# A change to a kernel

A Trainium2 kernel in raw Bass. Each change is traced through the code before it is run; then its result is given, and at the end why.

## The inputs

From the reference program:

~~~python
D_MODEL = 1024
BATCH = 1
SEQ = 512
DEPTH = 2
CTX_LEN = 256
GRID_W = 64
POOL_WINDOWS = (2, 4, 8, 16)
POOL_GROUPS = len(POOL_WINDOWS)
POOL_GROUP_DIM = D_MODEL // 8
POOL_DIM = POOL_GROUPS * POOL_GROUP_DIM
MLA_HEADS = 8
QK_NOPE = 64
QK_ROPE = 32
V_DIM = 64
Q_LORA = D_MODEL // 4
KV_LORA = D_MODEL // 8
QK_DIM = QK_NOPE + QK_ROPE
KV_OFF = POOL_DIM + Q_LORA
MIX_IN = POOL_DIM + Q_LORA + KV_LORA + QK_ROPE
MIX_OUT = POOL_DIM + MLA_HEADS * V_DIM
ROPE_THETA = 10000.0
Q_BLOCK = 128
CONV_WIDTH = 31
N_EXPERTS = 16
EXPERT_FF = D_MODEL
CAPACITY_FACTOR = 2
EPS = 1e-6
N_EVEN = (DEPTH + 1) // 2
N_ODD = DEPTH // 2
kernel_name = "hybrid_pool_mla_conformer_ecmoe_dit"
_drawn_inputs = setup_inputs
def setup_inputs(seed: int = 0) -> dict:
    key = jax.random.key(seed)
    ks = jax.random.split(key, 32)
    nrm = lambda k, shape, s: jax.random.normal(k, shape, jnp.float32) * s
    D, L = D_MODEL, DEPTH
    return {
        "x": nrm(ks[0], (BATCH, SEQ, D), 1.0),
        "c": nrm(ks[1], (BATCH, D), 1.0),
        "ctx": nrm(ks[2], (BATCH, CTX_LEN, D), 1.0),
        "c_ctx": nrm(ks[3], (D,), 1.0),
        "ada_w": nrm(ks[4], (L, D, 6 * D), 0.5 * D ** -0.5),
        "ada_b": nrm(ks[5], (L, 6 * D), 0.02),
        "norm1_g": 1.0 + nrm(ks[6], (L, D), 0.02),
        "norm2_g": 1.0 + nrm(ks[7], (L, D), 0.02),
        "mix_w_in": nrm(ks[8], (N_EVEN, D, MIX_IN), D ** -0.5),
        "pool_w": nrm(ks[9], (N_EVEN, POOL_GROUPS, POOL_GROUP_DIM, POOL_GROUP_DIM), POOL_GROUP_DIM ** -0.5),
        "pool_scale": 1.0 + nrm(ks[10], (N_EVEN, POOL_DIM), 0.1),
        "q_norm_g": 1.0 + nrm(ks[11], (N_EVEN, Q_LORA), 0.02),
        "kv_norm_g": 1.0 + nrm(ks[12], (N_EVEN, KV_LORA), 0.02),
        "w_uq": nrm(ks[13], (N_EVEN, Q_LORA, MLA_HEADS * QK_DIM), Q_LORA ** -0.5),
        "w_ukv": nrm(ks[14], (N_EVEN, KV_LORA, MLA_HEADS * (QK_NOPE + V_DIM)), KV_LORA ** -0.5),
        "mix_w_out": nrm(ks[15], (N_EVEN, MIX_OUT, D), MIX_OUT ** -0.5),
        "conv_w_pw1": nrm(ks[16], (N_ODD, D, 2 * D), D ** -0.5),
        "conv_b_pw1": nrm(ks[17], (N_ODD, 2 * D), 0.02),
        "conv_w_dw": nrm(ks[18], (N_ODD, CONV_WIDTH, D), CONV_WIDTH ** -0.5),
        "conv_b_dw": nrm(ks[19], (N_ODD, D), 0.02),
        "conv_ln_g": 1.0 + nrm(ks[20], (N_ODD, D), 0.02),
        "conv_ln_b": nrm(ks[21], (N_ODD, D), 0.02),
        "conv_w_pw2": nrm(ks[22], (N_ODD, D, D), D ** -0.5),
        "conv_b_pw2": nrm(ks[23], (N_ODD, D), 0.02),
        "router_w": nrm(ks[24], (L, D, N_EXPERTS), D ** -0.5),
        "exp_wg": nrm(ks[25], (L, N_EXPERTS, D, EXPERT_FF), D ** -0.5),
        "exp_wu": nrm(ks[26], (L, N_EXPERTS, D, EXPERT_FF), D ** -0.5),
        "exp_wd": nrm(ks[27], (L, N_EXPERTS, EXPERT_FF, D), EXPERT_FF ** -0.5),
        "final_g": 1.0 + nrm(ks[28], (D,), 0.02),
    }
def setup_inputs(seed=0):
    import zlib
    import numpy as np
    out = dict(_drawn_inputs(seed))
    spreads = {}
    factors = {'ctx': 6.266,
     'c_ctx': 2.984,
     'norm1_g': 8.0,
     'norm2_g': 6.322,
     'q_norm_g': 8.0,
     'kv_norm_g': 8.0,
     'conv_b_pw1': 28.027,
     'conv_b_dw': 26.583,
     'conv_ln_g': 37.239,
     'conv_ln_b': 53.746,
     'conv_b_pw2': 28.82,
     'final_g': 7.479}
    for name, (base, spread) in spreads.items():
        noise = np.random.default_rng([zlib.crc32(name.encode()), seed]).standard_normal(out[name].shape)
        drawn = base * np.exp(spread * noise) if base else spread * noise
        out[name] = __import__('jax').numpy.asarray(drawn.astype(out[name].dtype))
    for name, factor in factors.items():
        out[name] = (out[name] * factor).astype(out[name].dtype)
    return out
~~~

## The kernel

This version passes the check below. Parts that the changes do not touch are left out, as marked.

~~~python
import concourse.bass as bass
import numpy as np
from concourse import mybir
from contextlib import ExitStack
D = 1024
N = 512
NCTX = 256
T = N // 128
CT = NCTX // 128
KT = T + CT
K8 = D // 128
HEADS = 8
# ... lines 13 to 26 left out
HALO = CONVW // 2
EXPERTS = 16
PAIRS = EXPERTS // 2
# ... lines 30 to 35 left out
VEC_ROWS = 2 * K8 + 4 + 2 + 1
# ... lines 37 to 39 left out
LAT_ORDER = [4, 5, 0, 1, 2, 3]
# ... lines 41 to 48 left out
def conv_tables():
# ... lines 50 to 52 left out
    def rows(at):
        turn = angle * ((at[:, None] * wave) % 128)
        return np.cos(turn), np.sin(turn)
    tab = np.zeros((128, TAB_WORDS))
    for i, (w, t) in enumerate(WINDOW_PARTS):
        first, size = WINDOWS[w]
        at = t * 128 + np.arange(128) - (first - HALO)
        c, s = rows(at)
        inside = (at >= 0) & (at < size + 2 * HALO)
        tab[:, i * 128:(i + 1) * 128] = np.where(is_sin, s, c) * inside[:, None]
    c, s = rows(np.arange(WIN_ROWS))
    weight = np.where((wave == 0) | (wave == 64), 1.0, 2.0)[:, None] / 128
    tab[:, TAB_INV:TAB_INV + WIN_ROWS] = weight * c.T
    tab[:, TAB_INV + WIN_ROWS:TAB_SPEC] = weight * np.where(is_sin[:, None], s.T, -s.T)
    c, s = rows(np.arange(CONVW))
    tab[0:CONVW, TAB_SPEC:TAB_SPEC + 128] = np.where(is_sin, s, c)
    tab[0:CONVW, TAB_SPEC + 128:TAB_WORDS] = np.where(is_sin, c, s)
    return tab.astype(np.float32)
# ... lines 71 to 81 stand in the diff
    o += [("band", (0,), "V"), ("band", (1,), "V"), ("poolw", (0,), "S"), ("poolw", (1,), "S"),
          ("band", (2,), "V"), ("band", (3,), "V"), ("poolw", (2,), "S"), ("poolw", (3,), "S")]
    o += [("value", (k,), "VS"[k % 2]) for k in range(KT)]
    for s in range(2, EARLY):
        o += conditioning(s)
    return o
def product_and_route(kind):
    o = []
    for t in range(T):
        o += [(kind, (t, 0), "V")]
        if t == T - 1:
            o += [("affT", (0,), "S")]
        if t:
            o += [("hT", (t - 1, 0), "V"), ("hT", (t - 1, 1), "S")]
# ... lines 96 to 100 left out
    o += [("hT", (T - 1, 0), "V"), ("hT", (T - 1, 1), "S"), ("logit", (T - 1,), "V")]
    o += [("affT", (1,), "V")]
    ada, sel = (conditioning(EARLY + LATE + (kind == "pw2"))[i:i + 2] for i in (0, 2))
# ... lines 104 to 106 left out
def conv_items():
    def pair(kind, i):
        return [(kind, (i, 0), "V"), (kind, (i, 1), "V")]
    def turn(t):
        return [("h1T", (t, 0), "V"), ("h1T", (t, 1), "S")]
    def swish(w):
        return [("lnT", (w, 0), "S"), ("lnT", (w, 1), "S")]
    def glu(t, n):
        return ("pwg", (t, n), "V"), ("pwa", (t, n), "V")
    spec = [("spec", (i, h), "S") for i in range(2) for h in range(2)]
# ... lines 117 to 121 left out
    for t in (1, 2):
        g, a = glu(t, 0)
        o += [g] + pair("fwd", t - 1) + [a] + pair("inv", t - 1)
        g, a = glu(t, 1)
        o += [g, a] + swish(t - 1)
    g, a = glu(3, 0)
    o += [g] + pair("fwd", 2) + [a] + pair("inv", 2)
    g, a = glu(3, 1)
    o += [g] + pair("fwd", 3) + swish(2) + [a] + pair("inv", 3) + pair("fwd", 4)
    o += [("pw2", (0, 0), "V")] + swish(3) + pair("inv", 4) + pair("fwd", 5)
    o += [("pw2", (0, 1), "V")] + pair("inv", 5) + swish(4) + [("pw2", (1, 0), "V")] + swish(5)
    return o + product_and_route("pw2")[3:]
# ... lines 134 to 140 stand in the diff
def bank_of(n):
    start = max(s for s in (0, len(L0), IN_L1) if s <= n)
    return (n - start) % NB, n - NB if n - NB >= start else None
def drains(engine, through):
    return sum(e == engine for _, _, e in ITEMS[:through + 1])
SPARE = ((SLOTS, SLOTS + 1, SLOTS + 2), (15, 16, 17))
SPARED = SPARE[0] + SPARE[1]
FIRST_LOADS = (0, 1, 6, 2, 3, 7, 4, 5, 8)
ORDER = ([("ada", b) for b in range(4)] + [("mixin", 0), ("mixin", 1), ("band", 0)]
         + [("ada", b) for b in range(4, 2 * EARLY)] + [("late", 0), ("late", 1), ("mixout", 0), ("mixout", 1)]
         + [("ada", b) for b in range(2 * SECTIONS - 4, 2 * SECTIONS - 2)]
         + [("moe0", n) for n in range(12 * PAIRS) if n not in SPARED]
         + [("pw1", q) for q in range(4)] + [("pw2", 0), ("pw2", 1)]
         + [("ada", b) for b in range(2 * SECTIONS - 2, 2 * SECTIONS)]
         + [("moe1", n) for n in range(12 * PAIRS) if n not in SPARED])
GRANULE = {name: g for g, name in enumerate(ORDER)}
G_MIXIN, G_BAND, G_MIXOUT, G_PW1, G_PW2 = (GRANULE[(name, 0)] for name in ("mixin", "band", "mixout", "pw1", "pw2"))
MOE_GRANULES = 12 * PAIRS
def by_quarters(j, q):
    return isinstance(j, int) and ((j == 0 and q < 2) or j == PAIRS - 1)
# ... lines 161 to 164 left out
def last_use(g):
    name, i = ORDER[g]
    if name == "ada":
        return place(int(i >= 2 * SECTIONS - 2), "ada", i)
    if name == "pw1":
        return place(1, ("pwg", "pwa")[i % 2], T - 1, i // 2)
    return {"mixin": place(0, "zpool", T - 1), "band": place(0, "poolw", 3), "mixout": place(0, "mix", T - 1, i),
            "pw2": place(1, "pw2", T - 1, i)}[name]
class Chain:
    def __init__(self, eng, sem):
        self.eng, self.sem, self.n = eng, sem, 0
    def __call__(self, ins):
        self.n += 1
        ins.then_inc(self.sem, 1)
        self.eng.wait_ge(self.sem, self.n)
def build(nc, x_in, c_in, ctx_in, cctx_in, ada_w, ada_b, norm1_g, norm2_g, mix_w_in, pool_w, pool_scale,
          q_norm_g, kv_norm_g, w_uq, w_ukv, mix_w_out, pw1, b_pw1, w_dw, b_dw, ln_g, ln_b, pw2, b_pw2,
          router_w, exp_wg, exp_wu, exp_wd, final_g, small_tab, rope_tab, band_tab, out):
# ... lines 183 to 187 left out
    with stack:
        def sb(name, shape):
            return stack.enter_context(nc.sbuf_tensor(name, shape, fp32))
        def sem(name):
            return stack.enter_context(nc.semaphore(name))
# ... lines 193 to 201 left out
        ada_bias = sb("ada_bias", [128, 2, 6, K8])
        ng = sb("ng", [128, 2, 2, K8])
        cols = sb("cols", [128, 2, 6, 2, K8])
        amp = sb("amp", [128, 2, 2, 2, K8])
        router = sb("router", [128, 2, K8, EXPERTS])
# ... lines 207 to 212 left out
        vecT = sb("vecT", [128, VEC_ROWS])
# ... lines 214 to 224 left out
        def carver(at):
            here = [at]
            def cut(*shape):
                words = 1
                for s in shape:
# ... lines 230 to 232 left out
                assert here[0] <= ARENA, here[0]
                if len(shape) == 2:
                    v = v.rearrange("p (a b) -> p a b", a=shape[0])
                if len(shape) == 3:
                    v = v.rearrange("p (a b c) -> p a b c", a=shape[0], b=shape[1])
                return v
            return cut
        cut = carver(0)
# ... lines 241 to 258 left out
        vec_rows = exps_flat[:, 1280:1408]
# ... lines 260 to 269 left out
        assert T * N + 2 * LROW <= T * KT * 128
# ... lines 271 to 273 left out
        cut = carver(0)
# ... lines 275 to 284 left out
        assert spare[0].offset + SLOT_WORDS <= arena[:, ROUTE:].offset
        cut = carver(ROUTE)
# ... lines 287 to 289 left out
        gate_col = cut(PAIRS)
        token_col = cut(PAIRS)
        cut = carver(0)
# ... lines 293 to 301 left out
        assert token_row.offset + CAP <= token_iota.offset
        cut = carver(0)
# ... lines 304 to 309 left out
        ln_stats = cut(2, 6)
        ln_mv = cut(2)
        ln_ms = cut(1)
        ln_rstd = cut(1)
        assert ln_rstd.offset + 1 <= arena[:, ROUTE:].offset
        assert pw1_rows.offset >= spare[0].offset
        dw_rows = ada_rows[:, :, :].rearrange("p a b -> p (a b)")
        bias_row = y_win[:, 1, :]
        best_at = stack.enter_context(nc.sbuf_tensor("best_at", [128, CAP], mybir.dt.uint32))
        token_at = stack.enter_context(nc.sbuf_tensor("token_at", [128, PAIRS], mybir.dt.uint32))
        xs_rows = [xn[:, i, :] for i in range(2)]
        gates_dram = [[nc.dram_tensor(f"gates{l}{s}", (D,), fp32, kind="Internal").ap() for s in (2, 5)]
# ... lines 322 to 327 stand in the diff
        ctx_arrived = [sem(f"ctx_arrived{t}") for t in range(CT)]
        modulated_v, modulated_s = sem("modulated_v"), sem("modulated_s")
        slot_in = [sem(f"slot_in{q}") for q in range(SLOTS)]
        spare_in = [sem(f"spare_in{i}") for i in range(3)]
        moe_used = sem("moe_used")
        ones_set, cond_ready, filled, drained_v, drained_s = map(
            sem, ("ones_set", "cond_ready", "filled", "drained_v", "drained_s"))
        drained = {"V": drained_v, "S": drained_s}
        v_chain, p_chain = sem("v_chain"), sem("p_chain")
        ssq_ready, rstd_ready, xn_ready, x_updated = map(sem, ("ssq_ready", "rstd_ready", "xn_ready", "x_updated"))
        cols_ready, gates_saved, g1_in, g2_in = map(sem, ("cols_ready", "gates_saved", "g1_in", "g2_in"))
        late_filled, late_rows, late_turned, late_summed, late_added, section_summed = map(
            sem, ("late_filled", "late_rows", "late_turned", "late_summed", "late_added", "section_summed"))
        lat_ssq_ready, lat_rstd_ready = sem("lat_ssq_ready"), sem("lat_rstd_ready")
        q_staged, k_staged, v_staged, q_projected, k_projected, q_nope_done, k_nope_done, q_rope_done = map(
            sem, ("q_staged", "k_staged", "v_staged", "q_projected", "k_projected", "q_nope_done", "k_nope_done",
                  "q_rope_done"))
        max_step, scores_ready, bias_ready, exp_done, recip_done, exp_scaled, pT_ready, pT_drained, o_ready, o_done = map(
            sem, ("max_step", "scores_ready", "bias_ready", "exp_done", "recip_done", "exp_scaled", "pT_ready",
                  "pT_drained", "o_ready", "o_done"))
        odd_keys_set = sem("odd_keys_set")
        aff_exp_done, aff_ready, slots_ready = map(sem, ("aff_exp_done", "aff_ready", "slots_ready"))
        shift_ready, ranked = sem("shift_ready"), sem("ranked")
        xn_saved, iota_set, hot_built, xs_filled, xs_drained_v, xs_drained_s = map(
            sem, ("xn_saved", "iota_set", "hot_built", "xs_filled", "xs_drained_v", "xs_drained_s"))
        rows_in = [sem(f"rows_in{i}") for i in range(2)]
        silu_done, act_done, aT_filled, aT_drained_v, aT_drained_s, y_done, scat_filled, scat_added = map(
            sem, ("silu_done", "act_done", "aT_filled", "aT_drained_v", "aT_drained_s", "y_done", "scat_filled",
                  "scat_added"))
        tables_in, sig_done, ln_stats_done, ln_rstd_done, ln_ready, bias_in, bias_added = map(
            sem, ("tables_in", "sig_done", "ln_stats_done", "ln_rstd_done", "ln_ready", "bias_in", "bias_added"))
        final_in, out_ready, out_done = sem("final_in"), sem("out_ready"), sem("out_done")
        block = stack.enter_context(nc.Block())
        NORM = {("n1", 0): 0, "ctx": 4, ("n2", 0): 6, ("n1", 1): 10, ("n2", 1): 14, "final": 18}
        def column(v):
            return v.rearrange("(p k) -> p k", k=K8)
# ... lines 364 to 366 left out
        def _(sp):
            sp.dma_start(cond_raw[:, 0, :], column(c_in[0, :])).then_inc(cond_in, 16)
            sp.dma_start(cond_raw[:, 1, :], column(cctx_in)).then_inc(cond_in, 16)
            sp.dma_start(ident, small_tab[:, 0:128]).then_inc(consts_in, 16)
# ... lines 371 to 380 left out
            def load(g, parts):
                assert len(parts) == 1 + (g in TWO_DMAS)
                if g >= SLOTS:
                    slot_free(g)
                for dst, src in parts:
                    sp.dma_start(dst, src).then_inc(slot_in[g % SLOTS], 16)
            def load_ada(b):
                g = GRANULE[("ada", b)]
                l, s = divmod(b // 2, SECTIONS // 2)
                load(g, [(slot(g).rearrange("p (k n) -> p k n", k=K8), ada_blocks(l)[s, b % 2, :, :, :])])
            def ada_blocks(l):
# ... lines 392 to 404 stand in the diff
                load(g, [(slot(g)[:, 0:4 * MIX_IN].rearrange("p (k n) -> p k n", k=4),
                          mix_w_in[0, :, :].rearrange("(p h k) n -> p h k n", h=2, k=4)[:, h, :, :])])
            sp.dma_start(rope_q, rope_tab[:, 0:N]).then_inc(attn_w_in, 16)
            sp.dma_start(rope_k.rearrange("p a t r -> p (a t r)"), rope_tab[:, N:N + 2 * T * ROPE])\
# ... lines 409 to 417 stand in the diff
                slot_free(G_LATE + b)
                sp.dma_start(late_slot(b), ada_blocks(0)[EARLY, b, :, :, :]).then_inc(slot_in[(G_LATE + b) % SLOTS], 16)
            def load_granule(l, j, q, dst, arrived):
                w = (exp_wg, exp_wu, exp_wd)[q // 4]
                src = w[l, :, :, :].rearrange("(g e) (p k) n -> g p e (k n)", e=2, k=K8)
                if by_quarters(j, q):
                    sp.dma_start(dst.rearrange("p (e n) -> p e n", e=2),
                                 src[j, :, :, 2 * D * (q % 4):2 * D * (q % 4 + 1)]).then_inc(arrived, 16)
                    return
                rows = src[j, :, q % 2, 4 * D * (q // 2 % 2):4 * D * (q // 2 % 2 + 1)]
                if dst is not None:
                    sp.dma_start(dst, rows).then_inc(arrived, 16)
                    return
                sp.dma_start(spare_parts[0], rows[:, 0:2 * D]).then_inc(arrived, 16)
                for i in range(2):
                    sp.dma_start(spare_parts[1 + i], rows[:, (2 + i) * D:(3 + i) * D]).then_inc(arrived, 16)
            def spare_free(l, i):
                if i == 0 and l == 0:
                    sp.wait_ge(o_done, HEADS)
                elif i == 0:
                    sp.wait_ge(drained_v, drains("V", place(1, "inv", len(WINDOWS) - 1, 1)))
                elif i == 1:
                    sp.wait_ge(filled, place(l, "logit", T - 1) + 1)
                else:
# ... lines 442 to 447 stand in the diff
                g = GRANULE[(f"moe{l}", n)]
                slot_free(g)
                load_granule(l, n // 12, n % 12, slot(g), slot_in[g % SLOTS])
            def load_first_pairs(l):
                for n in FIRST_LOADS:
                    if n in SPARE[0]:
                        spare_free(l, SPARE[0].index(n))
                        load_spare(l, n, SPARE[0].index(n))
                    else:
                        load_slot(l, n)
                for n in range(len(FIRST_LOADS), 24):
# ... lines 459 to 482 left out
            for b in range(2 * (EARLY + LATE), 2 * SECTIONS - 2):
                load_ada(b)
            load_first_pairs(0)
            with sp.Fori(2, PAIRS - 1, 1) as j:
                load_pair(0, j)
            for n in range(12 * (PAIRS - 1), MOE_GRANULES):
# ... lines 489 to 505 left out
            for b in range(2 * SECTIONS - 2, 2 * SECTIONS):
                load_ada(b)
            load_first_pairs(1)
            with sp.Fori(2, PAIRS - 1, 1) as j:
                load_pair(1, j)
            for n in range(12 * (PAIRS - 1), MOE_GRANULES):
# ... lines 512 to 517 left out
        def _(pe):
# ... lines 519 to 522 left out
            def drained_through(n, engines="VS"):
                for e in engines:
                    if drains(e, n):
                        pe.wait_ge(drained[e], drains(e, n))
# ... lines 527 to 542 left out
                    last = nc.tensor.matmul(PS[:, bank_of(n)[0], :], catT[:, k, t * 128:(t + 1) * 128], w,
                                            start=k == 0, stop=k == K8 - 1)
                return last
            def keep_warm(count):
                for _ in range(count):
                    nc.tensor.matmul(PS[:, 7, :], ones[:, :], x[:, 0, 0:N], start=True, stop=True)
            def fill(n):
                l = n >= IN_L1
                kind, args, _ = ITEMS[n]
                bank, before = bank_of(n)
                if before is not None:
                    e = ITEMS[before][2]
# ... lines 555 to 575 stand in the diff
                            last = transpose(B[:, t * 128:(t + 1) * 128], xn[:, t, args[0]::K8])
                    else:
                        for i in range(4):
                            last = transpose(B[:, i * 128:(i + 1) * 128],
                                             ctx_x[:, i % 2, 2 * args[0] + i // 2::K8])
                elif kind in ("zlat", "zpool"):
                    t = args[0]
                    for modulated in (modulated_v, modulated_s):
                        pe.wait_ge(modulated, 2 if t < T else 1)
                    a, b = (0, POOL) if kind == "zpool" else (POOL, MIX_IN) if t < T else (POOL + QL, MIX_IN)
                    for k in range(K8):
                        if k % 4 == 0:
                            wait_granule(G_MIXIN + k // 4)
                        w = slot(G_MIXIN + k // 4)[:, (k % 4) * MIX_IN + a:(k % 4) * MIX_IN + b]
                        h = hT[:, k, t * 128:(t + 1) * 128] if t < T else hcT[:, k, (t - T) * 128:(t - T + 1) * 128]
                        last = nc.tensor.matmul(B[:, 0:b - a], h, w, start=k == 0, stop=k == K8 - 1)
# ... lines 592 to 597 stand in the diff
                            transpose(B[:, i * 128:(i + 1) * 128], row[:, i * 128:(i + 1) * 128])
                    transpose(B[:, 256:384], row[:, QL:QL + KVL])
                    last = transpose(B[0:64, 384:512], row[:, QL + KVL:LROW])
                elif kind == "band":
                    g = args[0]
                    drained_through(place(0, "zpool", T - 1), "S")
                    if g == 0:
                        wait_granule(G_BAND)
                    bands = slot(G_BAND)[:, 0:20 * 128].rearrange("p (g b n) -> p g b n", g=4, b=5)
                    for o in range(T):
                        near = [i for i in (o - 1, o, o + 1) if 0 <= i < T]
                        for i in near:
# ... lines 610 to 612 left out
                elif kind == "poolw":
                    g = args[0]
                    pe.wait_ge(drained_v, drains("V", place(0, "band", g)))
                    w = slot(G_BAND)[:, 20 * 128:24 * 128].rearrange("p (g n) -> p g n", g=4)
                    last = nc.tensor.matmul(B, w[:, g, :], diffT[:, g % 2, :], start=True, stop=True)
                elif kind == "value":
                    kt = args[0]
                    drained_through(place(0, "latT", 3), "S")
# ... lines 621 to 640 left out
                elif kind == "logit":
                    t = args[0]
                    drained_through(place(l, "hT", t, 1))
                    for k in range(K8):
                        last = nc.tensor.matmul(B[:, 0:EXPERTS], hT[:, k, t * 128:(t + 1) * 128],
                                                router[:, int(l), k, :], start=k == 0, stop=k == K8 - 1)
# ... lines 647 to 650 left out
                elif kind == "slotT":
                    pe.wait_ge(ranked, 1 + l)
                    keep_warm(2)
                    pe.wait_ge(slots_ready, 1 + l)
                    for i, row in enumerate((token_row, gates)):
                        for e in range(2):
                            last = nc.tensor.matmul(B[64 * e:64 * e + 64, i * PAIRS:(i + 1) * PAIRS], row[0:EXPERTS, :],
# ... lines 658 to 663 left out
                elif kind in ("pwg", "pwa"):
                    t, c = args
                    drained_through(place(1, "h1T", t, 1))
# ... lines 667 to 672 left out
                elif kind == "fwd":
                    w, h = args
                    tiles = window_tiles(w)
                    pe.wait_ge(drained_v, drains("V", place(1, "pwa", tiles[-1], h)))
# ... lines 677 to 680 left out
                elif kind == "inv":
                    w, h = args
                    size = WINDOWS[w][1]
                    pe.wait_ge(drained_v, drains("V", place(1, "fwd", w, h)))
# ... lines 685 to 694 left out
                elif kind == "pw2":
# ... lines 696 to 698 left out
                    pe.wait_ge(drained_s, drains("S", place(1, "lnT", ends[-1], 1)))
# ... lines 700 to 704 left out
            for n in range(len(L0)):
                fill(n)
            drained_through(len(L0) - 1)
            S = [PS[:, 2 * b:2 * b + 2, :].rearrange("p a b -> p (a b)") for b in range(2)]
# ... lines 709 to 719 left out
            def project_keys(j):
# ... lines 721 to 723 left out
                nc.tensor.matmul(S[0][:, 0:512], wk_stage, kvT[:, 0:512], start=True, stop=True)
                nc.tensor.matmul(S[0][:, 512:768], wk_stage, kvT[:, 512:768], start=True, stop=True)\
                  .then_inc(k_projected, 1)
            def score(h, odd, qt):
# ... lines 728 to 732 left out
                for a, b in ((0, 512), (512, 768)):
                    last = nc.tensor.matmul(S[qt % 2][:, a:b], qT[:, qt * 128:(qt + 1) * 128], keys[odd][:, a:b],
# ... lines 735 to 805 left out
            mix_part(len(L0), 0, K8 // 2)
            turn(HEADS - 1, 2)
            mix_part(len(L0), K8 // 2, K8 - 1)
            turn(HEADS - 1, 3)
            mix_part(len(L0) + 1, 0, K8 - 1)
# ... lines 811 to 813 left out
            for n in range(len(L0), IN_L1):
                fill(n)
            def turn_rows(l, j, odd):
                g = j + PAIRS * l
                if isinstance(j, int):
                    pe.wait_ge(rows_in[odd], 16 * (PAIRS // 2 * l + j // 2 + 1))
                else:
                    pe.wait_ge(rows_in[odd], j * 8 + 16 * (PAIRS // 2 * l) + 16 - 8 * odd)
# ... lines 822 to 879 left out
            def pair(l, j, odd):
                g = j + PAIRS * l
                first, last_pair = (isinstance(j, int) and j == i for i in (0, PAIRS - 1))
# ... lines 883 to 902 left out
            def mixture(l):
                keep_warm(6)
# ... lines 905 to 907 left out
                with pe.Fori(1, PAIRS // 2 - 1, 1) as i:
                    pair(l, 2 * i, 0)
                    pair(l, 2 * i + 1, 1)
                pair(l, PAIRS - 2, 0)
                pair(l, PAIRS - 1, 1)
# ... lines 913 to 919 left out
        def _(act_e):
# ... lines 921 to 926 left out
            def save_gate(l, s):
                act_e.dma_start(column(gates_dram[l][s // 3]), cols[:, l, s, 0, :]).then_inc(gates_saved, 16)
# ... lines 929 to 932 left out
            def drain(n):
# ... lines 934 to 936 left out
                if engine == "S":
                    act_e.wait_ge(filled, n + 1)
                    if drains("S", n - 1):
                        act_e.wait_ge(drained_s, drains("S", n - 1))
                if kind == "zlat":
                    t = args[0]
                    act_e.wait_ge(filled, n + 1)
                    if t != LAT_ORDER[0]:
                        act_e.wait_ge(lat_ssq_ready, LAT_ORDER.index(t))
# ... lines 946 to 958 left out
                if kind == "logit":
                    t = args[0]
                    act_e.wait_ge(drained_v, drains("V", n))
# ... lines 962 to 965 left out
                if kind == "pwg":
                    t, c = args
                    act_e.wait_ge(drained_v, drains("V", n))
# ... lines 969 to 971 left out
                if kind == "sel" and args in ((2, 1), (SECTIONS - 1, 1)):
                    act_e.wait_ge(drained_v, drains("V", n))
                    save_gate(*((0, 2) if args[0] == 2 else (1, 5)))
                    return
                if kind == "sel" and args == (1, 1):
                    act_e.wait_ge(drained_v, drains("V", n))
                    act_e.wait_ge(drained_s, drains("S", n))
# ... lines 979 to 987 left out
                if engine != "S":
# ... lines 989 to 991 left out
                elif kind == "xT":
# ... lines 993 to 998 left out
                elif kind == "latT":
# ... lines 1000 to 1005 left out
                    at = (t - T if t >= T else CT + t) * 128
                    sc.activation(kvT[:, at:at + 128], B[:, 256:384], ACT.Copy, scale=kvg[:, 0:1])
                    last = sc.activation(kT[64:128, at:at + 128], B[0:64, 384:512], ACT.Copy)
# ... lines 1009 to 1026 left out
                elif kind == "spec":
                    i, h = args
                    last = sc.activation(spectra[:, i, h * N:(h + 1) * N], B, ACT.Copy)
                elif kind == "lnT":
                    w, i = args
                    first, size = WINDOWS[w]
                    for q in range(4):
                        k = 4 * i + q
                        last = sc.activation(hT[:, k, first:first + size], B[:, 128 * q:128 * q + size], ACT.Silu,
                                             bias=lnb[:, k:k + 1], scale=lng[:, k:k + 1])
                last.then_inc(drained_s, 1)
            act_e.wait_ge(cond_in, 32)
# ... lines 1039 to 1066 stand in the diff
                act_e.wait_ge(q_projected, h + 1)
                if not isinstance(h, int) or h > 0:
                    act_e.wait_ge(scores_ready, 4 * h)
                sc.activation(qT[0:NOPE, :], PS[0:NOPE, 7, :], ACT.Copy).then_inc(q_nope_done, 1)
            def two_keys(j):
                act_e.wait_ge(k_projected, j + 1)
                if not isinstance(j, int) or j > 0:
                    act_e.wait_ge(scores_ready, 8 * j)
                for odd in range(2):
                    sc.activation(keys[odd][0:NOPE, :], S[0][64 * odd:64 * odd + NOPE, 0:768], ACT.Copy)\
                      .then_inc(k_nope_done, 1)
            def output(j, odd):
# ... lines 1079 to 1086 left out
            def head(j, odd, first, more, late):
                h = 2 * j + odd
                for qt in range(T):
# ... lines 1090 to 1094 left out
                    sc.activation(exps[:, qt % 2, :], S[qt % 2][:, 0:768], ACT.Exp, bias=biases[:, qt:qt + 1],
# ... lines 1096 to 1107 left out
            act_e.wait_ge(drained_s, drains("S", len(L0) - 1))
# ... lines 1109 to 1120 left out
            for n in range(len(L0), IN_L1):
                if n == place(0, "mix", 1, 1):
                    load_gate(0, 5, 3)
                drain(n)
# ... lines 1125 to 1131 left out
            def pair(l, j, more):
                g = j + PAIRS * l
# ... lines 1134 to 1141 left out
            def mixture(l):
                gathered(l, PAIRS * l)
                with act_e.Fori(0, PAIRS - 1, 1) as j:
# ... lines 1145 to 1148 left out
                pair(l, PAIRS - 1, False)
            mixture(0)
            load_gate(1, 2, 3)
            for t in range(T):
                act_e.wait_ge(scat_added, 8 * PAIRS - 8 + 2 * t + 2)
                square(NORM[("n1", 1)] + t, x[:, t, :], xn[:, t, :])
            for n in range(IN_L1, len(ITEMS)):
                drain(n)
            load_gate(1, 5, 4)
            mixture(1)
            for t in range(T):
                act_e.wait_ge(scat_added, 16 * PAIRS - 8 + 2 * t + 2)
                square(NORM["final"] + t, x[:, t, :], xn[:, t, :])
        @block.vector
        def _(dve):
# ... lines 1164 to 1168 left out
            def amplitude(l, norm, samples=1):
                for i in range(samples):
                    last = v.scalar_tensor_tensor(amp[:, l, norm, i, :], cols[:, l, 3 * norm + 1, i, :], 1.0,
                                                  ng[:, l, norm, :], ALU.add, ALU.mult)
                return last
            cols_flat = cols[:, :, :, :, :].rearrange("p a b v k -> p (a b v k)")
            bias_flat = ada_bias[:, :, :, :].rearrange("p a b k -> p (a b k)")
# ... lines 1176 to 1183 left out
            def residual(l, t, half, B):
# ... lines 1185 to 1187 left out
                v.tensor_tensor(tmp, B, g1_row[:, half * N:(half + 1) * N], ALU.mult).then_inc(drained_v, 1)
                dve.wait_ge(drained_v, drains("V", place(l, "pw2" if l else "mix", t, half)))
# ... lines 1190 to 1193 left out
            def fold_router(l):
                r = router[:, l, :, :]
# ... lines 1196 to 1200 left out
            def choose(l):
                dve.wait_ge(drained_s, drains("S", place(l, "affT", 0)))
# ... lines 1203 to 1228 left out
                v.tensor_tensor(to, to, far, ALU.add).then_inc(slots_ready, 1)
            def drain(n):
                l = int(n >= IN_L1)
                kind, args, engine = ITEMS[n]
                B = PS[:, bank_of(n)[0], :]
                if engine != "V":
                    return
                dve.wait_ge(filled, n + 1)
                if n:
                    dve.wait_ge(drained_v, drains("V", n - 1))
                if kind == "params":
                    last = v.tensor_copy(vecT[:, :], B[:, 0:VEC_ROWS])
# ... lines 1241 to 1247 stand in the diff
                    chain(section_sum(s, 1, B))
                    if s == 1:
                        chain(section_bias(s))
                        amplitude(0, 0, 2).then_inc(drained_v, 1)
                    else:
                        section_bias(s).then_inc(drained_v, 1)
                    dve.wait_ge(drained_v, drains("V", n))
                    if s == 1:
                        for i, ks in ((1, (0, 1, 4, 5)), (0, range(0, K8, 2))):
                            for k in ks:
                                part = (hT, hcT)[i][:, k, :]
                                last = v.tensor_scalar(part, part, amp[:, 0, 0, i, k:k + 1], cols[:, 0, 0, i, k:k + 1],
# ... lines 1260 to 1262 left out
                elif kind == "xT":
# ... lines 1264 to 1267 left out
                elif kind == "zlat":
                    t = args[0]
                    seq = LAT_ORDER.index(t)
                    row = lat[:, seq % 2, :]
                    dve.wait_ge(lat_rstd_ready, seq + 1)
                    if seq >= 2:
                        dve.wait_ge(filled, place(0, "latT", LAT_ORDER[seq - 2]) + 1)
# ... lines 1275 to 1296 left out
                elif kind == "band":
                    if args[0] >= 2:
                        dve.wait_ge(filled, place(0, "poolw", args[0] - 2) + 1)
# ... lines 1300 to 1319 left out
                elif kind == "affT":
                    v.tensor_copy(affT[32:LISTS, :], B[0:EXPERTS, 0:N // 2]).then_inc(drained_v, 1)
                    dve.wait_ge(drained_v, drains("V", n))
# ... lines 1323 to 1326 left out
                elif kind == "logit":
# ... lines 1328 to 1333 left out
                    v.tensor_scalar(shifted[:, t, :], shifted[:, t, :], aff_cols[:, 0, t:t + 1], None, ALU.subtract)\
                     .then_inc(drained_v, 1)
# ... lines 1336 to 1344 left out
                elif kind == "slotT":
                    v.tensor_copy(token_at[:, :], B[:, 0:PAIRS])
                    v.tensor_copy(token_col, B[:, 0:PAIRS])
                    v.tensor_copy(gate_col, B[:, PAIRS:2 * PAIRS]).then_inc(drained_v, 1)
# ... lines 1349 to 1360 left out
                elif kind == "fwd":
                    w, h = args
                    if w:
                        dve.wait_ge(filled, place(1, "inv", w - 1, h) + 1)
                    else:
                        dve.wait_ge(drained_s, drains("S", place(1, "spec", 1, 1)))
# ... lines 1367 to 1369 left out
                elif kind == "inv":
                    w, h = args
                    size = WINDOWS[w][1]
                    if w >= 2:
                        dve.wait_ge(filled, place(1, "lnT", w - 2, 1) + 1)
# ... lines 1375 to 1377 left out
                    chain(v.tensor_tensor(y[:, h * N:(h + 1) * N], B[0:size, :], dwb_row[0:size, h * N:(h + 1) * N],
                                          ALU.add))
                    v.bn_stats(ln_stats[0:size, h, :], y[:, h * N:(h + 1) * N]).then_inc(drained_v, 1)
                    if h == 1:
                        dve.wait_ge(drained_v, drains("V", n))
                        v.bn_aggr(ln_mv[0:size, :], ln_stats[0:size, :, :].rearrange("p a b -> p (a b)"))\
                         .then_inc(ln_stats_done, 1)
                        dve.wait_ge(ln_rstd_done, w + 1)
                        v.tensor_scalar(y, y, ln_mv[0:size, 0:1], ln_rstd[0:size, :], ALU.subtract, ALU.mult)\
                         .then_inc(ln_ready, 1)
                        dve.wait_ge(ln_ready, w + 1)
                    return
# ... lines 1390 to 1402 stand in the diff
            def rotate(h):
                dve.wait_ge(q_projected, h + 1)
                if not isinstance(h, int) or h > 0:
                    dve.wait_ge(scores_ready, 4 * h)
                v.tensor_tensor(qT[64:128, :], PS[64:128, 7, :], rope_q[64:128, :], ALU.mult).then_inc(q_rope_done, 1)
            def turned(h, qt):
                dve.wait_ge(pT_ready, 4 * h + qt + 1)
                if not (isinstance(h, int) and h == 0):
                    dve.wait_ge(o_ready, h)
                v.tensor_copy(pT[:, qt, :], PT[:, 0:768]).then_inc(pT_drained, 1)
            def divide(h, qt):
# ... lines 1414 to 1419 left out
            def head(h, first, more, late):
                for qt in range(T):
# ... lines 1422 to 1428 left out
                    v.reduce_max(maxima[:, qt:qt + 1], S[qt % 2][:, 0:768], AX.X).then_inc(max_step, 1)
                    dve.wait_ge(max_step, unit + 1)
                    v.tensor_scalar(biases[:, qt:qt + 1], maxima[:, qt:qt + 1], -SCALE, None, ALU.mult)\
                     .then_inc(bias_ready, 1)
                    if late and qt == 3:
                        dve.wait_ge(late_turned, 2 * h + 2)
                        section_sum(h + EARLY, 1, PS[:, 7, :]).then_inc(section_summed, 1)
                    if qt:
                        divide(h, qt - 1)
                    if late and qt == 3:
                        dve.wait_ge(section_summed, h + 1)
                        section_bias(h + EARLY).then_inc(late_added, 1)
                    if qt and not (first and qt < 2):
                        turned(*((h, qt - 2) if qt > 1 else (h - 1, qt + 2)))
# ... lines 1443 to 1448 stand in the diff
                head(h, False, True, True)
            head(HEADS - 2, False, True, False)
            head(HEADS - 1, False, False, False)
            turned(HEADS - 1, 2)
            turned(HEADS - 1, 3)
            dve.wait_ge(late_added, LATE)
            chain(amplitude(0, 1))
            fold_router(0)
            for n in range(len(L0), IN_L1):
                drain(n)
            def gathered(l, g):
# ... lines 1460 to 1469 left out
            def scattered_last(l):
                for t in range(T):
                    scattered(PAIRS * l + PAIRS - 1, [t])
# ... lines 1473 to 1477 left out
            def pair(l, j, first, more):
                g = j + PAIRS * l
# ... lines 1480 to 1498 left out
            def mixture(l):
                gathered(l, PAIRS * l)
# ... lines 1501 to 1503 left out
                with dve.Fori(1, PAIRS - 1, 1) as j:
                    pair(l, j, False, True)
                pair(l, PAIRS - 1, False, False)
            dve.wait_ge(drained_v, drains("V", IN_L1 - 1))
# ... lines 1508 to 1510 left out
            for n in range(IN_L1, len(ITEMS)):
                drain(n)
            dve.wait_ge(drained_v, drains("V", len(ITEMS) - 1))
# ... lines 1514 to 1521 left out
        def _(pool):
# ... lines 1523 to 1531 left out
            for seq, t in enumerate(LAT_ORDER):
# ... lines 1533 to 1554 left out
            def stage_two_heads(j):
# ... lines 1556 to 1560 left out
                if isinstance(j, int):
                    pool.wait_ge(drained_v, drains("V", len(L0) - 1))
                    pool.wait_ge(drained_s, drains("S", len(L0) - 1))
# ... lines 1564 to 1570 left out
            def gather_rows(l):
# ... lines 1572 to 1574 left out
                pool.wait_ge(drained_v, drains("V", place(l, "slotT")))
                for j in range(PAIRS):
                    if j >= 2:
                        pool.wait_ge(xs_filled, 2 * (PAIRS * l + j - 2) + 2)
                    p.indirect_dma_start(xs_rows[j % 2], None, xn_dram[l],
                                         bass.IndirectOffsetOnAxis(ap=token_at[:, j:j + 1], axis=0))\
                     .then_inc(rows_in[j % 2], 16)
# ... lines 1582 to 1604 left out
_INS = ["x", "c", "ctx", "c_ctx", "ada_w", "ada_b", "norm1_g", "norm2_g", "mix_w_in", "pool_w", "pool_scale",
        "q_norm_g", "kv_norm_g", "w_uq", "w_ukv", "mix_w_out", "conv_w_pw1", "conv_b_pw1", "conv_w_dw", "conv_b_dw",
        "conv_ln_g", "conv_ln_b", "conv_w_pw2", "conv_b_pw2", "router_w", "exp_wg", "exp_wu", "exp_wd", "final_g"]
# ... lines 1608 to 1634 left out
def kernel(**inputs):
# ... lines 1636 to 1642 left out
    arrays, args = {}, []
    for name, a in given.items():
        arrays[f"in_{name}_dram"] = a
        args.append(nc.dram_tensor(f"in_{name}_dram", a.shape, _mybir.dt.from_np(a.dtype), kind="ExternalInput").ap())
# ... lines 1647 to 1650 left out
~~~

## The check

Each version is built for the chip and then run in the instruction-level simulator with its race detector on. The run must end, and the outputs must be finite and agree with the reference within bounds. A version can fail by a data race, a semaphore race, a deadlock, NaN or inf, wrong values, a read of memory that it has not written, or a refusal by the build. The simulator fills memory that was never written with NaN and refuses most reads of bytes that still belong to an earlier tile.

## Change 1, to the kernel above

~~~diff
--- before.py
+++ after.py
@@ -71,11 +71,10 @@
 def conditioning(s):
     return [("ada", (2 * s,), "S"), ("ada", (2 * s + 1,), "S"), ("sel", (s, 0), "V"), ("sel", (s, 1), "V")]
 def l0_items():
-    o = conditioning(0) + [("params", (), "V")]
-    o += [("xT", (k,), "VS"[k % 2]) for k in range(K8)]
+    o = [("xT", (k,), "VS"[k % 2]) for k in range(K8)]
     o += [("cT", (k,), "VS"[k % 2]) for k in range(K8 // 2)]
-    o += conditioning(1)
-    o += [("zlat", (4,), "V"), ("zlat", (5,), "V"), ("zlat", (0,), "V"), ("latT", (4,), "S"),
+    o += conditioning(0) + conditioning(1)
+    o += [("zlat", (4,), "V"), ("zlat", (5,), "V"), ("zlat", (0,), "V"), ("params", (), "V"), ("latT", (4,), "S"),
           ("zpool", (0,), "S"), ("latT", (5,), "S"), ("zlat", (1,), "V"), ("latT", (0,), "S"),
           ("zpool", (1,), "S"), ("zlat", (2,), "V"), ("latT", (1,), "S"), ("zpool", (2,), "S"),
           ("zlat", (3,), "V"), ("latT", (2,), "S"), ("zpool", (3,), "S"), ("latT", (3,), "S")]
@@ -134,7 +133,6 @@
 L0, MIX, CONV = l0_items(), mix_items(), conv_items()
 ITEMS = L0 + MIX + CONV
 IN_L1 = len(L0) + len(MIX)
-OPENING = len(conditioning(0))
 PLACES = {(n >= IN_L1, kind, args): n for n, (kind, args, _) in enumerate(ITEMS)}
 def place(layer, kind, *args):
     return PLACES[(layer == 1, kind, args)]
@@ -322,6 +320,7 @@
                       for l in range(2)]
         xn_dram = [nc.dram_tensor(f"xn_rows{i}", (N, D), fp32, kind="Internal").ap() for i in range(2)]
         PS = stack.enter_context(nc.psum_tensor("PS", [128, 8, N], fp32))
+        first_bias_in = sem("first_bias_in")
         cond_in, consts_in, params_in, small_in, attn_w_in = map(
             sem, ("cond_in", "consts_in", "params_in", "small_in", "attn_w_in"))
         x_arrived = [sem(f"x_arrived{t}") for t in range(T)]
@@ -392,13 +391,11 @@
                 return ada_w[l, :, :].rearrange("(p k) (s b n) -> s b p k n", k=K8, b=2, n=N)
             def late_slot(b):
                 return slot(G_LATE + b).rearrange("p (k n) -> p k n", k=K8)
-            for b in range(2):
-                load_ada(b)
             for t in range(T):
                 sp.dma_start(x[:, t, :], x_in[0, t * 128:(t + 1) * 128, :]).then_inc(x_arrived[t], 16)
             for t in range(CT):
                 sp.dma_start(ctx_x[:, t, :], ctx_in[0, t * 128:(t + 1) * 128, :]).then_inc(ctx_arrived[t], 16)
-            for b in range(2, 4):
+            for b in range(4):
                 load_ada(b)
             for h in range(2):
                 g = G_MIXIN + h
@@ -409,9 +406,21 @@
               .then_inc(attn_w_in, 16)
             sp.dma_start(uq, w_uq[0, :, :].rearrange("(k p) n -> p k n", p=128)).then_inc(attn_w_in, 16)
             sp.dma_start(ukv, w_ukv[0, :, :]).then_inc(attn_w_in, 16)
+            at = 0
+            for v in (ln_g[0, :], ln_b[0, :], pool_scale[0, :], q_norm_g[0, :], kv_norm_g[0, :]):
+                n = v.shape[0] // 128
+                sp.dma_start(vec_rows[at:at + n, :], v.rearrange("(c p) -> c p", p=128)).then_inc(params_in, 16)
+                at += n
+            assert at == VEC_ROWS
             load(G_BAND, [(slot(G_BAND)[:, 0:20 * 128], band_tab),
                           (slot(G_BAND)[:, 20 * 128:24 * 128].rearrange("p (g n) -> p g n", g=4),
                            pool_w[0, :, :, :].rearrange("g p n -> p g n"))])
+            sp.dma_start(ng[:, 0, 1, :], column(norm2_g[0, :])).then_inc(small_in, 16)
+            for i in range(2):
+                sp.dma_start(ng[:, 1, i, :], column((norm1_g, norm2_g)[i][1, :])).then_inc(small_in, 16)
+            sp.dma_start(ada_bias[:, 1, :, :], ada_b[1, :].rearrange("(s p k) -> p s k", s=6, k=K8)).then_inc(small_in, 16)
+            for l in range(2):
+                sp.dma_start(router[:, l, :, :], router_w[l, :, :].rearrange("(p k) e -> p k e", k=K8))                  .then_inc(small_in, 16)
             for b in range(4, 2 * EARLY):
                 load_ada(b)
             for b in range(2):
@@ -442,6 +451,7 @@
                     sp.wait_ge(xn_saved, 16 * T * (l + 1))
                     sp.wait_ge(x_updated, 8 * l + 8)
                     sp.wait_ge(drained_v, drains("V", place(l, "sel", SECTIONS - 2 + l, 1)))
+                    sp.wait_ge(rows_in[0], 16 * (PAIRS // 2 * l + 1))
             def load_spare(l, n, i):
                 load_granule(l, n // 12, n % 12, (*spare, None)[i], spare_in[i])
             def load_slot(l, n):
@@ -555,21 +565,22 @@
                     pe.wait_ge(drained[e], drains(e, before))
                 B = PS[:, bank, :]
                 if kind == "params":
-                    pe.wait_ge(consts_in, 16)
                     pe.wait_ge(params_in, 16 * 5)
                     last = transpose(B[:, 0:VEC_ROWS], vec_rows[0:VEC_ROWS, :], VEC_ROWS)
                 elif kind == "ada":
                     g = GRANULE[(kind, args[0])]
                     pe.wait_ge(cond_ready, 2)
+                    if args[0] in (2, 3):
+                        keep_warm(3)
                     wait_granule(g)
                     w = slot(g).rearrange("p (k n) -> p k n", k=K8)
                     last = ada_block(w, bank)
                 elif kind == "sel":
                     drained_through(n - 1, "S")
-                    if args[0] == 0:
-                        pe.wait_ge(consts_in, 16)
                     last = ada_turn(bank, args[1])
                 elif kind in ("xT", "cT"):
+                    if n == 0:
+                        pe.wait_ge(consts_in, 16)
                     pe.wait_ge(xn_ready, T if kind == "xT" else T + CT)
                     if kind == "xT":
                         for t in range(T):
@@ -592,6 +603,8 @@
                 elif kind == "latT":
                     t = args[0]
                     pe.wait_ge(drained_v, drains("V", place(0, "zlat", t)))
+                    if t == LAT_ORDER[0]:
+                        pe.wait_ge(drained_v, drains("V", place(0, "params")))
                     row = lat[:, LAT_ORDER.index(t) % 2, :]
                     if t < T:
                         for i in range(2):
@@ -1039,28 +1052,15 @@
             for v in range(2):
                 sc.activation(cond[:, :, 16 * v:16 * v + 16], cond_raw[:, v, :].unsqueeze(2).to_broadcast([128, K8, 16]),
                               ACT.Silu).then_inc(cond_ready, 1)
-            for l in range(2):
-                act_e.dma_start(ada_bias[:, l, :, :], ada_b[l, :].rearrange("(s p k) -> p s k", s=6, k=K8))\
-                  .then_inc(small_in, 16)
-                act_e.dma_start(ng[:, l, 0, :], column(norm1_g[l, :])).then_inc(small_in, 16)
-                act_e.dma_start(ng[:, l, 1, :], column(norm2_g[l, :])).then_inc(small_in, 16)
-                act_e.dma_start(router[:, l, :, :], router_w[l, :, :].rearrange("(p k) e -> p k e", k=K8))\
-                  .then_inc(small_in, 16)
-            at = 0
-            for v in (ln_g[0, :], ln_b[0, :], pool_scale[0, :], q_norm_g[0, :], kv_norm_g[0, :]):
-                n = v.shape[0] // 128
-                act_e.dma_start(vec_rows[at:at + n, :], v.rearrange("(c p) -> c p", p=128)).then_inc(params_in, 16)
-                at += n
-            assert at == VEC_ROWS
-            for n in range(OPENING):
-                drain(n)
+            act_e.dma_start(ada_bias[:, 0, :, :], ada_b[0, :].rearrange("(s p k) -> p s k", s=6, k=K8))              .then_inc(first_bias_in, 16)
+            act_e.dma_start(ng[:, 0, 0, :], column(norm1_g[0, :])).then_inc(first_bias_in, 16)
             for t in range(T):
                 act_e.wait_ge(x_arrived[t], 16)
                 square(t, x[:, t, :], xn[:, t, :])
             for t in range(CT):
                 act_e.wait_ge(ctx_arrived[t], 16)
                 square(NORM["ctx"] + t, ctx_x[:, t, :], (g1_row, g2_row)[t][:, :])
-            for n in range(OPENING, len(L0)):
+            for n in range(len(L0)):
                 drain(n)
             S = [PS[:, 2 * b:2 * b + 2, :].rearrange("p a b -> p (a b)") for b in range(2)]
             def queries(h):
@@ -1241,7 +1241,7 @@
                 elif kind == "sel":
                     s, half = args
                     if s == 0:
-                        dve.wait_ge(small_in, 16 * 8)
+                        dve.wait_ge(first_bias_in, 16 * 2)
                     if half == 0:
                         section_sum(s, 0, B).then_inc(drained_v, 1)
                         return
@@ -1390,13 +1390,11 @@
                 last.then_inc(drained_v, 1)
             v.memset(ones[:, :], 1.0).then_inc(ones_set, 1)
             v.memset(minus_half[:, :], -0.5).then_inc(ones_set, 1)
-            for n in range(OPENING):
-                drain(n)
             for t in range(T):
                 normalise(t, xn[:, t, :], x[:, t, :])
             for t in range(CT):
                 normalise(NORM["ctx"] + t, ctx_x[:, t, :], ctx_x[:, t, :])
-            for n in range(OPENING, len(L0)):
+            for n in range(len(L0)):
                 drain(n)
             S = [PS[:, 2 * b:2 * b + 2, :].rearrange("p a b -> p (a b)") for b in range(2)]
             PT = PS[:, 4:6, :].rearrange("p a b -> p (a b)")
@@ -1443,6 +1441,7 @@
                 if more:
                     rotate(h + 1)
                 divide(h, 3)
+            dve.wait_ge(small_in, 16 * 6)
             rotate(0)
             head(0, True, True, True)
             with dve.Fori(1, LATE, 1) as h:
~~~

### Trace

1. Hunks in order.
   - `l0_items`: `xT`/`cT` move first, then `conditioning(0)` and `conditioning(1)`; `params` moves to just after `zlat` (0), before `latT` (4). Item indices, PSUM banks and `filled`/`drained` counts shift.
   - `OPENING` goes; the split opening loops on ScalarE and VectorE go with it.
   - New semaphore `first_bias_in`.
   - SP: four `ada` loads after x and ctx; the `vec_rows` loads (`params_in`) and six `small_in` loads move here from ScalarE's queue.
   - `spare_free`: extra wait on `rows_in[0]`.
   - PE `fill`: the `consts_in` wait moves to `n == 0`; `keep_warm(3)` before `ada` 2 and 3; `latT` of `LAT_ORDER[0]` waits for the drain of `params`.
   - ScalarE: only `ada_bias` layer 0 and `ng[:, 0, 0]` stay, on `first_bias_in`.
   - VectorE: `sel` s = 0 waits `first_bias_in` 32; `small_in` 96 is waited before `rotate(0)`.

2. New item numbers. `xT` takes 0 to 7, `cT` 8 to 11, `conditioning(0)` 12 to 15 and `conditioning(1)` 16 to 19. Then `zlat` (4) = 20, `zlat` (5) = 21, `zlat` (0) = 22, `params` = 23, `latT` (4) = 24, `zpool` (0) = 25. V-drained items: four of `xT`, two of `cT`, four `sel`, making 10 through item 19; `zlat` (4), (5), (0) make 11, 12, 13, and `params` makes 14.

3. Constants: is `ident` present before its first transpose? Item 0 is `xT` (0), and `if n == 0: pe.wait_ge(consts_in, 16)` precedes it on PE. Later `sel` and `params` transposes follow on the same queue, after that wait. This closes.

4. Counts of the moved loads. `vec_rows`: five DMAs of 8, 8, 4, 2 and 1 rows, 23 = `VEC_ROWS` = 16 + 4 + 2 + 1, matching `params_in, 16 * 5`. `small_in`: 1 + 2 + 1 + 2 = 6 DMAs, matching `16 * 6`. `first_bias_in`: two DMAs, 32. Each wait asks for the full total, as the Trainium skill's DMA page requires: only the full 16 per DMA means the data landed. These agree.

5. Is anything now read before `small_in`? `amplitude(0, 0, 2)` at s = 1 reads `ng[:, 0, 0]`, and `section_bias` there uses layer 0 of `ada_bias`; both are under `first_bias_in`. `amplitude(0, 1)` and `fold_router(0)` run after the attention heads, so after the wait of 96. The bodies of `section_bias` and `fold_router` are left out, but the printed calls show layer 0.

6. Does `vec_rows` = `exps_flat[:, 1280:1408]` get overwritten before `params` reads it? The assertion `T * N + 2 * LROW <= T * KT * 128` suggests that pool rows and latent rows share a region; the exact carving is left out. `zpool` (0) is item 25, and its ScalarE drain waits `filled >= 26`, which comes after the `params` transpose at 23. No printed line shows an overwrite.

7. `keep_warm(3)` writes `PS[:, 7, :]`. Does any item own bank 7? `NB` is left out, so this stays open. Its operand `x` has landed: `xT` on the same PE queue already waited `xn_ready >= T`, which follows normalisation from x.

8. The new wait on `latT` (4). The line is `if t == LAT_ORDER[0]: pe.wait_ge(drained_v, drains("V", place(0, "params")))`, with `LAT_ORDER[0]` = 4. PE therefore waits for `drained_v >= 14` before it issues item 24. Can VectorE reach 14 without item 24?
   VectorE runs `for n in range(len(L0)): drain(n)` in order: items 20, 21, 22, 23.
   - Item 20, `zlat` (4): seq 0, no `latT` wait; `drained_v` = 11.
   - Item 21, `zlat` (5): seq 1, the same; `drained_v` = 12.
   - Item 22, `zlat` (0): `LAT_ORDER.index(0)` = 2, so `if seq >= 2: dve.wait_ge(filled, place(0, "latT", LAT_ORDER[seq - 2]) + 1)` applies. `LAT_ORDER[0]` = 4, `latT` (4) is item 24, and the wait is `filled >= 25`.
   - Item 23, `params`: reached only after item 22.

9. Question: can `filled` reach 25 another way? `fill(n)` runs on PE in order, and the drains' `filled, n + 1` waits fix one increment per item. After `params` it stands at 24. The twenty-fifth is `latT` (4), which waits for `drained_v >= 14`. VectorE stands at 12, inside item 22, waiting for 25. Each queue stands at a wait that only the other can release. ScalarE cannot help: `drained_v` is VectorE's, and `filled` is PE's.
   In the earlier order `params` came before the `zlat` items and `latT` (4) waited only for the drain of `zlat` (4), item 20's kind, so no such cycle arose.

10. Could PE be stopped earlier? `params` waits only for `params_in` and its bank's earlier drain. The bank owner NB items back is an item VectorE or ScalarE has already drained for any sizeable NB; a stall there would be a hang as well.

11. The rest, briefly. `spare_free`'s `rows_in[0] >= 16 * (PAIRS // 2 * l + 1)` asks for the first gather of the layer; it concerns the mixture, which comes long after item 24. The moved `ada` loads keep the order b = 0 to 3, as `ORDER` lists them, so their granules are unchanged.

12. Weighing. The open points (bank 7 in step 7, the region in step 6) are only possible faults. The cycle of steps 8 and 9 holds on every schedule, because both waits are in-order on their queues and the counts 14 and 25 follow from the item list. The forecast is that PE stops at `latT` (4) and VectorE at `zlat` (0), and the run does not end.

Verdict before the run: it deadlocks (chance of passing: 3 in 100).

### Result

The version deadlocked.

~~~text
DeadlockException: Deadlock detected!
simulate(): machine quiescent with 28 timeline(s) still parked — deadlock:
  core 0 I-4527: parked on SemWait { wait: SyncWait { sync_type: semaphore, id: 126, ant_name: Some("filled"), wait_mode: sem_ge_imm, wait_value: Some(25), wait_reg: None }, receive_overhead_ns: 4 }
  core 0 I-5262: parked on SemWait { wait: SyncWait { sync_type: semaphore, id: 126, ant_name: Some("filled"), wait_mode: sem_ge_imm, wait_value: Some(25), wait_reg: None }, receive_overhead_ns: 7 }
  core 0 I-661: parked on SemWait { wait: SyncWait { sync_type: semaphore, id: 127, ant_name: Some("drained_v"), wait_mode: sem_ge_imm, wait_value: Some(14), wait_reg: None }, receive_overhead_ns: 29 }
  core 0 I-6622: parked on SemWait { wait: SyncWait { sync_type: semaphore, id: 145, ant_name: Some("lat_ssq_ready"), wait_mode: sem_ge_imm, wait_value: Some(4), wait_reg: None }, receive_overhead_ns: 35 }
[cut]
~~~

## Trying a fix

Steps 8 and 9 found this cycle: the two waits on `filled` 25 include VectorE's at `zlat` (0), and `drained_v` 14 is PE's before `latT` (4). `params` must drain before `zlat` (0), so it moves ahead of `zlat` (4). The message is cut.

~~~diff
--- before.py
+++ after.py
@@ -75,5 +75,5 @@
     o += [("cT", (k,), "VS"[k % 2]) for k in range(K8 // 2)]
     o += conditioning(0) + conditioning(1)
-    o += [("zlat", (4,), "V"), ("zlat", (5,), "V"), ("zlat", (0,), "V"), ("params", (), "V"), ("latT", (4,), "S"),
+    o += [("params", (), "V"), ("zlat", (4,), "V"), ("zlat", (5,), "V"), ("zlat", (0,), "V"), ("latT", (4,), "S"),
           ("zpool", (0,), "S"), ("latT", (5,), "S"), ("zlat", (1,), "V"), ("latT", (0,), "S"),
           ("zpool", (1,), "S"), ("zlat", (2,), "V"), ("latT", (1,), "S"), ("zpool", (2,), "S"),
~~~

`params` becomes item 20 and `drained_v` reaches 11 there, then 12 and 13 at `zlat` (4) and (5). PE's waits before `latT` (4) need only 11 and 12, so `filled` reaches 25. Items from 24 on keep their numbers, and `vec_rows` is read before any `zlat` drain starts. Bank 7 under `keep_warm(3)` and the moved loads remain possible second faults, because left-out lines govern them. Chance of passing: 85 in 100.

The patched version passed the check.

The run confirms that the cycle is gone and that no second fault failed the check; the patched version was not run on a chip. The moved loads and `keep_warm(3)` were not tested alone. "need only 11 and 12" omits the bank wait, `pe.wait_ge(drained[e], drains(e, before))`. The patch cures the fault. PE now meets the `params_in` wait before three `zlat` fills; placing `params` directly ahead of `zlat` (0) would also break the cycle.

## Why change 1 failed

A queue that runs in order may wait for a drain only if the draining queue reaches it without needing, directly or through another engine, anything that the first queue does only after that wait. VectorE's rule is `if seq >= 2`. Before the change, `params` stood ahead of every `zlat` and the added wait was absent.

On a chip (not run) these waits could not be met either; the skill page on hangs lists an unsatisfiable set of semaphore waits as a cause.

The trace in hindsight. The forecast was right: step 8 decided it, and step 9 closed the cycle.

One false aside, in step 9: the earlier `latT` (4) "waited only for the drain of `zlat` (4)". Every `fill` whose `before` is not None also runs `pe.wait_ge(drained[e], drains(e, before))`. The finding does not depend on it.

Step 10 guessed at "any sizeable `NB`"; the parked wait on 14 shows that PE got past `params`. Steps 6 and 7 rested on left-out carving and `NB`. The patched version keeps `keep_warm(3)` and the region of `vec_rows`, with `params` three items earlier, and its check met no failure there.

To carry over. When an item moves in a list that several engines walk in order, or a wait on its drain is added, check whether the draining engine must first pass an item that waits, directly or through another engine, for the fill now held back or for a later one.
